# A change to a kernel

A Trainium2 kernel in Tile for eight cores. Each change is traced through the code before it is run; then its result is given, and at the end why.

## The inputs

From the reference program:

~~~python
D_MODEL = 1024
BATCH = 1
SEQ = 512
DEPTH = 1
GRID_W = 64
CTX_LEN = 256
RET_HEADS = 4
RET_QK = 128
RET_V = 256
RET_CHUNK = 128
RET_ROPE_BASE = 10000.0
MLA_HEADS = 8
MLA_NOPE = 64
MLA_ROPE = 32
MLA_V = 64
MLA_Q_RANK = 384
MLA_KV_RANK = 256
ROPE_BASE = 10000.0
Q_BLOCK = 128
D_FF = -(-8 * D_MODEL // (3 * 256)) * 256
IN_SPLITS = (RET_HEADS * RET_QK, RET_HEADS * RET_QK, RET_HEADS * RET_V, RET_HEADS * RET_V,
             MLA_Q_RANK, MLA_KV_RANK, MLA_ROPE, D_MODEL, D_MODEL)
IN_WIDTH = sum(IN_SPLITS)
LN_EPS = 1e-5
RMS_EPS = 1e-6
kernel_name = 'hybrid_retention_mla_prefix_dit_block'
_drawn_inputs = setup_float32
def setup_float32(seed: int = 0) -> dict:
    key = jax.random.key(0)
    ks = jax.random.split(key, 22)
    f32 = jnp.float32
    beta = (8.0 * DEPTH) ** -0.25
    def nrm(k, shape, scale):
        return jax.random.normal(k, shape, f32) * scale
    dec0 = jnp.log(jnp.exp2(5.0 + jnp.arange(RET_HEADS, dtype=f32)) - 1.0)
    return {
        'x': nrm(ks[0], (BATCH, SEQ, D_MODEL), 1.0),
        'c': nrm(ks[1], (BATCH, D_MODEL), 1.0),
        'ctx': nrm(ks[2], (BATCH, CTX_LEN, D_MODEL), 1.0),
        'c_ctx': nrm(ks[3], (D_MODEL,), 1.0),
        'w_ada': nrm(ks[4], (DEPTH, D_MODEL, 6 * D_MODEL), D_MODEL ** -0.5),
        'b_ada': nrm(ks[5], (DEPTH, 6 * D_MODEL), 0.02),
        'w_in': nrm(ks[6], (DEPTH, D_MODEL, IN_WIDTH), D_MODEL ** -0.5),
        'ret_decay_f': dec0 + nrm(ks[7], (DEPTH, RET_HEADS), 0.1),
        'ret_decay_b': dec0 + nrm(ks[8], (DEPTH, RET_HEADS), 0.1),
        'w_ret_o': nrm(ks[9], (DEPTH, RET_HEADS * RET_V, D_MODEL), beta * (RET_HEADS * RET_V) ** -0.5),
        'mla_q_norm': 1.0 + nrm(ks[10], (DEPTH, MLA_Q_RANK), 0.02),
        'w_uq': nrm(ks[11], (DEPTH, MLA_Q_RANK, MLA_HEADS * (MLA_NOPE + MLA_ROPE)), MLA_Q_RANK ** -0.5),
        'mla_kv_norm': 1.0 + nrm(ks[12], (DEPTH, MLA_KV_RANK), 0.02),
        'w_ukv': nrm(ks[13], (DEPTH, MLA_KV_RANK, MLA_HEADS * (MLA_NOPE + MLA_V)), MLA_KV_RANK ** -0.5),
        'w_mla_o': nrm(ks[14], (DEPTH, MLA_HEADS * MLA_V, D_MODEL), beta * (MLA_HEADS * MLA_V) ** -0.5),
        'w_out': nrm(ks[15], (DEPTH, D_MODEL, D_MODEL), beta * D_MODEL ** -0.5),
        'ln1_g': 1.0 + nrm(ks[16], (DEPTH, D_MODEL), 0.02),
        'ln1_b': nrm(ks[17], (DEPTH, D_MODEL), 0.02),
        'w_gu': nrm(ks[18], (DEPTH, D_MODEL, 2 * D_FF), D_MODEL ** -0.5),
        'w_down': nrm(ks[19], (DEPTH, D_FF, D_MODEL), beta * D_FF ** -0.5),
        'ln2_g': 1.0 + nrm(ks[20], (DEPTH, D_MODEL), 0.02),
        'ln2_b': nrm(ks[21], (DEPTH, D_MODEL), 0.02),
    }
def setup_float32(seed=0):
    import zlib
    import numpy as np
    out = dict(_drawn_inputs(seed))
    spreads = {}
    factors = {'ctx': 3.847,
     'b_ada': 3.48,
     'mla_q_norm': 8.0,
     'w_uq': 4.912,
     'mla_kv_norm': 8.0,
     'ln1_g': 2.773,
     'ln1_b': 2.757,
     'ln2_g': 2.942,
     'ln2_b': 2.748}
    for name, (base, spread) in spreads.items():
        noise = np.random.default_rng([zlib.crc32(name.encode()), seed]).standard_normal(out[name].shape)
        drawn = base * np.exp(spread * noise) if base else spread * noise
        out[name] = __import__('jax').numpy.asarray(drawn.astype(out[name].dtype))
    for name, factor in factors.items():
        out[name] = (out[name] * factor).astype(out[name].dtype)
    return out
def setup_inputs():
    return {k: jnp.asarray(v).astype(jnp.bfloat16) for k, v in setup_float32(0).items()}
~~~

## The kernel

This version passes the check below. Parts that the changes do not touch are left out, as marked.

~~~python
import numpy as np
import ml_dtypes
from concourse import mybir
import concourse.bass as bass
from concourse.kernels.custom_comms.operand import DstId, remote_transfer
from concourse.libnrt import PhysicalAddress, get_dma_mask_from_physical, logical_to_physical_core_id
BF = mybir.dt.bfloat16
F32 = mybir.dt.float32
HF = mybir.dt.float16
ACT = mybir.ActivationFunctionType
ALU = mybir.AluOpType
AX = mybir.AxisListType
C8 = ("core_a", "core_b", "hbm")
G8 = [list(range(8))]
ds = bass.ds
ALPHA = 2.0 ** 0.25
def input_shard_spec():
    return {"w_ada": (None, C8, None), "c": (None, C8), "c_ctx": (C8,)}
def _tables():
    bf = ml_dtypes.bfloat16
    t = {}
    t["ident"] = np.eye(128, dtype=np.float32).astype(bf)
# ... lines 23 to 58 left out
        cc = 128 * u + j
# ... lines 60 to 96 left out
def kernel(tc, ins, outs):
    nc = tc.nc
    T = {k: nc.inline_tensor(v, name="tb_" + k) for k, v in _tables().items()}
    V, S, PE, GP, SY = nc.vector, nc.scalar, nc.tensor, nc.gpsimd, nc.sync
    with tc.sbuf_pool(name="sb", bufs=1) as sb, tc.psum_pool(name="ps", bufs=8) as pp:
        tags = {"w1": "A", "pT": "B", "wdn": "A", "wdq": "B", "bc": "B", "wg": "C", "mf": "C", "kvc": "D", "sil": "D",
                "va": "E", "acts": "E", "xs": "F", "fd": "F", "dexp": "G", "ubd": "G", "wro": "Q", "o2": "Q", "dtm": "J", "ax": "J", "il": "H", "q1": "H", "rel": "I",
                "q2": "I", "rtab": "L", "axa": "L", "hc": "M", "xa": "M",
                "esq": "N", "tq": "N", "wuq": "O", "tt": "O", "wada": "P", "late": "P"}
        def T_(name, shape, dt=BF):
            return sb.tile(list(shape), dt, name=name, tag=tags.get(name, name))
        def PS(shape=(128, 512), dt=F32):
            return pp.tile(list(shape), dt, name="ps", tag="ps")
        def load(dst, src, gate=None, eng=SY):
            i = eng.dma_start(out=dst, in_=src)
            if gate is not None:
                tc.add_manual_dep(i.ins, gate.ins.name,
                                  mybir.DependencyInfo(mybir.DependencyClass.Sync, mybir.DependencyReason.DATA), reason="pace")
            return i
        dum = T_("dum", (128, 2), F32)
        V.memset(dum[:], 0.0)
        S.activation(out=dum[:], in_=dum[:], func=ACT.Silu)
# ... lines 119 to 122 left out
        load(ident[:], T["ident"][:, :])
        wada = T_("wada", (128, 6144))
        for i in range(2):
            load(wada[:, i * 1024:(i + 1) * 1024], ins["w_ada"][0, :, i * 1024:(i + 1) * 1024])
        ones = T_("ones", (128, 512))
        V.memset(ones[:], 1.0)
# ... lines 129 to 131 left out
        ada1r = T_("ada1r", (128, 8, 32), F32)
        ada2r = T_("ada2r", (128, 8, 32), F32)
        strx = T_("strx", (128, 2, 256))
        e2r = T_("e2r", (128, 8, 480), HF)
        retr = T_("retr", (128, 4, 512))
        mlr = T_("mlr", (128, 4, 256))
        zrv = T_("zrv", (128, 4, 512))
        tar = T_("tar", (128, 4, 512))
# ... lines 140 to 142 left out
        fin = T_("fin", (128, 2, 8, 256))
        recv = [ada1r, ada2r, strx, e2r, retr, mlr, zrv, tar, trr, str_, fr, fin]
        names = ["A1", "E2", "ST", "RT", "A2", "ML", "Z", "T", "TO", "F0", "F1", "N0", "N1", "E2L", "TOL"]
        ET = mybir.EngineType
        with tc.collective(replica_groups=G8, shared_outs=[r[:] for r in recv], sems=len(names)) as cc, \
                tc.manual_schedule(engines={ET.PE, ET.DVE, ET.Activation, ET.Pool}):
            sem = {n: cc.sems[i] for i, n in enumerate(names)}
            def bcast(name, dst, src):
                inc = cc.remote_dma_broadcast_einops(dst, src, remote_sem=sem[name], repeat="R p f -> S p R f")
                cc.wait_inc(sem[name], inc, acquire=[dst])
            def link(base, node, a, b):
                pa, pb = (logical_to_physical_core_id(base + r, node, trn_type="TRN2") for r in (a, b))
                return get_dma_mask_from_physical(pa, pb), pb
            def send(name, items, acquire, only=None, local=None):
                plans = {me: items(me) for me in range(8)}
                def count(base, node, me):
                    return sum(bin(link(base, node, s, me)[0]).count("1") for s in range(8) for it in plans[s] if it[0] == me)
                total = 0
                for arm in tc.SwitchCoreId([ET.Pool], n=512):
# ... lines 162 to 168 left out
                    if local is not None:
                        n_l = sum(bin(link(base, arm.node_id_4, me, r)[0]).count("1") for r, _, _ in plans[me])
                        cc.wait_inc(sem[name + "L"], n_l, acquire_for_writing=local, block_collective=True)
                    total = count(base, arm.node_id_4, me)
                    if only is not None and me == only:
# ... lines 174 to 176 left out
            def send_quad(*parts):
                for arm in tc.SwitchCoreId([ET.Pool], n=512):
                    me = arm.logical % 8
                    base = arm.logical - me
                    for name, items, _ in parts:
                        plan = items(me)
                        per = 16 // len(plan)
                        trs = []
                        for i, (r, dst, src) in enumerate(plan):
                            m, pd = link(base, arm.node_id_4, me, r)
                            mine = ((1 << per) - 1) << (i * per)
                            assert m & mine == mine
                            pa = PhysicalAddress.from_phys(pd, node_id=arm.node_id_4)
                            trs.append(remote_transfer(dst_ids=[DstId(rid=pa.rid, pnc=pa.pnc)], dma_engine_mask=mine, remote_sem=sem[name].sem, src=src, dst=dst))
                        cc.remote_dma_fused(trs)
                for name, _, acquire in parts:
                    cc.wait_inc(sem[name], 16, acquire=acquire)
            def quad(me):
                return [me - me % 4 + (me % 4 + i) % 4 for i in range(4)]
            decr = T_("decr", (128, 2))
            load(decr[:, 0:1], ins["ret_decay_f"][:, ds(g, 1)].partition_broadcast(128).rearrange("q a b -> q (a b)"), eng=S)
            load(decr[:, 1:2], ins["ret_decay_b"][:, ds(g, 1)].partition_broadcast(128).rearrange("q a b -> q (a b)"), eng=S)
            xs = T_("xs", (128, 2, 1024))
            load(xs[:], ins["x"][0].rearrange("(h t p) d -> p h t d", h=2, p=128)[:, ds(u, 1), :, :].rearrange("p a t d -> p (a t) d"))
            cs_ = T_("cs", (128, 1024))
            load(cs_[:], ins["ctx"][0][ds(u * 128, 128), :])
            vrow = T_("vrow", (69, 128))
            load(vrow[0:48, :], ins["b_ada"][0].rearrange("(k p) -> k p", p=128), eng=GP)
# ... lines 205 to 208 left out
            pc = T_("pc", (128, 76), F32)
            load(pc[:], T["pc"][:, :, :][ds(pid, 1), :, :].rearrange("a p f -> (a p) f"), eng=GP)
            half = T_("half", (128, 2), F32)
            GP.memset(half[:], -0.5)
            eps = T_("eps", (128, 1), F32)
            GP.memset(eps[:], 1e-5)
            def warm(n):
                w_ = PS()
                for _ in range(n):
                    PE.matmul(w_[:], lhsT=ones[:, 0:128], rhs=ones[:], start=True, stop=True)
            warm(6)
            p0 = PS((128, 2), BF)
            PE.transpose(p0[:], crow[:], ident[0:2, 0:2])
            sc = T_("sc", (128, 2), HF)
            S.activation(out=sc[:], in_=p0[:], func=ACT.Silu)
            warm(3)
            pa = PS((128, 16, 2))
            for j in range(16):
                PE.matmul(pa[:, j, :], lhsT=wada[:, j * 128:(j + 1) * 128], rhs=sc[:], start=True, stop=True)
            ada1 = T_("ada1", (128, 32), F32)
            gA1 = V.tensor_copy(out=ada1[:], in_=pa[:].rearrange("p j c -> p (j c)"))
            bcast("A1", ada1r[:], ada1[:])
            dec = T_("dec", (128, 2), F32)
            V.tensor_copy(out=dec[:], in_=decr[:])
# ... lines 233 to 239 left out
            rel = T_("rel", (128, 2, 256), F32)
            GP.iota(rel[:], pattern=[[-128, 2], [1, 256]], base=0, channel_multiplier=-1, allow_small_or_imprecise_dtypes=True)
            il = T_("il", (128, 2, 256), F32)
            GP.iota(il[:, 0, :], pattern=[[1, 256]], base=1, channel_multiplier=0, allow_small_or_imprecise_dtypes=True)
            GP.iota(il[:, 1, :], pattern=[[-1, 256]], base=256, channel_multiplier=0, allow_small_or_imprecise_dtypes=True)
            identh = T_("identh", (128, 128), HF)
            GP.tensor_copy(out=identh[:], in_=ident[:])
# ... lines 247 to 256 left out
            w1 = T_("w1", (128, 8, 768))
            load(w1[:, :, 128:256], w_in[:, :, ds(g * 128 + 512, 128)], gA1)
            load(w1[:, :, 0:128], w_in[:, :, ds(g * 128, 128)], gA1)
            rtab = T_("rtab", (128, 2, 512))
            load(rtab[:], T["rtab"][:, :, :, :][ds(u, 1), :, :, :].rearrange("a p c f -> (a p) c f"), gA1)
            perm = T_("perm", (128, 128))
            load(perm[:], T["perm"][:, :], gA1)
            load(w1[:, :, 256:512], w_in[:, :, ds(g * 256 + 1024, 256)], gA1)
            wuq = T_("wuq", (128, 3, 2, 128))
            wuqv = ins["w_uq"][0].rearrange("(c p) f -> p c f", p=128)
            for hh in range(2):
                load(wuq[:, :, hh, 0:96], wuqv[:, :, ds(g * 192 + hh * 96, 96)], gA1)
            wkv = T_("wkv", (128, 2, 2, 2, 64))
            load(wkv[:].rearrange("p c h a e -> p c (h a e)"), ins["w_ukv"][0].rearrange("(c p) f -> p c f", p=128)[:, :, ds(g * 256, 256)], gA1)
            qtab = T_("qtab", (128, 256), F32)
            load(qtab[64:128, :], T["qtab"][:, :, :][ds(u, 1), :, :].rearrange("a p f -> (a p) f"), gA1)
            px_ = []
            for kk in range(2):
# ... lines 275 to 290 left out
            mod = T_("mod", (128, 16, 2), F32)
            V.tensor_reduce(out=mod[:].rearrange("p j c -> p (j c)"), in_=ada1r[:].rearrange("p r f -> p f r"), axis=AX.X, op=ALU.add)
            V.tensor_tensor(out=mod[:], in0=mod[:], in1=vcol[:, 0:16].unsqueeze(2).broadcast_to([128, 16, 2]), op=ALU.add)
            V.tensor_scalar(out=mod[:, 8:16, :], in0=mod[:, 8:16, :], scalar1=1.0, scalar2=None, op0=ALU.add)
            hT = T_("hT", (128, 8, 256), HF)
            hc = T_("hc", (128, 8, 128), HF)
            hE = T_("hE", (128, 8, 96), HF)
            def modulate(dst, src, k, c):
                if k < 4:
                    V.tensor_scalar(out=dst, in0=src, scalar1=mod[:, 8 + k, c:c + 1], scalar2=mod[:, k, c:c + 1], op0=ALU.mult, op1=ALU.add)
                else:
                    S.activation(out=dst, in_=src, func=ACT.Identity, scale=mod[:, 8 + k, c:c + 1], bias=mod[:, k, c:c + 1])
            for k in (0, 4, 1, 5, 2, 6, 3, 7):
                modulate(hE[:, k, 0:64], px_[k // 4][:, k % 4, ds(g * 64, 64)], k, 0)
                modulate(hE[:, k, 64:96], pct[k // 4][:, k % 4, ds(g * 32, 32)], k, 1)
            for k in (0, 4, 1, 5, 2, 6, 3, 7):
                modulate(hT[:, k, :], px_[k // 4][:, k % 4, :], k, 0)
# ... lines 308 to 328 left out
            S.activation(out=esq[:, 0:384], in_=pe1[:], func=ACT.Square, accum_out=ess[:, 0:1])
            V.tensor_scalar(out=ess[:, 0:1], in0=ess[:, 0:1], scalar1=1.0 / 384, scalar2=1e-6, op0=ALU.mult, op1=ALU.add)
            S.activation(out=esq[:, 384:640], in_=pe2[:, 0:256], func=ACT.Square, accum_out=ess[:, 1:2])
            S.activation(out=dum[:], in_=dum[:], func=ACT.Exp)
            nd = T_("nd", (96, 672), HF)
            k1 = T_("k1", (96, 32), F32)
            k2 = T_("k2", (96, 32), F32)
            V.tensor_scalar(out=ess[:, 1:2], in0=ess[:, 1:2], scalar1=1.0 / 256, scalar2=1e-6, op0=ALU.mult, op1=ALU.add)
            GP.tensor_tensor(out=ess[:], in0=ess[:], in1=half[0:96, 0:2], op=ALU.pow)
            V.tensor_tensor(out=k1[:], in0=pe2[:, 256:288], in1=pc[0:96, 12:44], op=ALU.mult)
# ... lines 339 to 341 left out
            for s_ in range(2):
                V.tensor_tensor(out=k2v[:, :, s_, :], in0=ev[:, :, 1 - s_, :], in1=kv_[:, :, s_, :], op=ALU.mult)
            V.tensor_tensor(out=nd[:, 640:672], in0=k1[:], in1=k2[:], op=ALU.add)
            V.tensor_scalar(out=nd[:, 0:384], in0=pe1[:], scalar1=ess[:, 0:1], scalar2=None, op0=ALU.mult)
            S.activation(out=nd[:, 384:640], in_=pe2[:, 0:256], func=ACT.Identity, scale=ess[:, 1:2])
# ... lines 347 to 359 left out
            def e2items(me):
                out = []
                for r in [(me + i) % 8 for i in range(8)]:
                    same = r // 4 == me // 4
                    n = 480 if same else 288
                    out.append((r, e2r[:, me % 4 + (0 if same else 4), 0:n], e2s[:, 0:n]))
                return out
# ... lines 367 to 376 left out
            gK = V.tensor_tensor(out=kq1[:], in0=pqk[:].rearrange("p a b -> p (a b)"), in1=rtab[:, 0, :], op=ALU.mult)
            load(w1[:, :, 512:768], w_in[:, :, ds(g * 256 + 2048, 256)], gK)
            wg = T_("wg", (128, 8, 512))
            load(wg[:, :, 0:256], w_in[:, :, ds(g * 256 + 3744, 256)], gK)
            load(wg[:, :, 256:512], w_in[:, :, ds(g * 256 + 4768, 256)], gK)
            um = T_("um", (24, 14), F32)
            load(um[:], T["um"][:, :], gK)
            xq = T_("xq", (128, 2, 256))
            load(xq[:], ins["x"][0].rearrange("(h t p) d -> p h t d", h=2, p=128)[:, ds(u, 1), :, ds(g * 256, 256)].rearrange("p a t d -> p (a t) d"), gK)
            load(wada[:, 2048:4096], ins["w_ada"][0, :, 2048:4096], gK)
            pqk2 = PS()
            PE.matmul(pqk2[:], lhsT=perm[:], rhs=kb[:], start=True, stop=True)
            V.tensor_tensor(out=kq2[:], in0=pqk2[:], in1=rtab[:, 1, :], op=ALU.mult)
            kq = T_("kq", (128, 2, 256))
            V.tensor_tensor(out=kq[:].rearrange("p a b -> p (a b)"), in0=kq1[:], in1=kq2[:], op=ALU.add)
            for k in (0, 4, 1, 5, 2, 6, 3, 7):
                modulate(hc[:, k, :], pct[k // 4][:, k % 4, :], k, 1)
# ... lines 394 to 405 left out
            def vmm(t):
                for k in range(8):
                    PE.matmul(pvv[:, t, :], lhsT=hT[:, k, t * 128:(t + 1) * 128], rhs=w1[:, k, 256:512], start=k == 0, stop=k == 7)
# ... lines 409 to 420 left out
            for j in range(2):
                PE.matmul(pat_[:, j, :], lhsT=kq[:, 0, j * 128:(j + 1) * 128], rhs=kq[:, 1, :], start=True, stop=True)
            at = T_("at", (128, 2, 256))
            V.tensor_tensor(out=at[:].rearrange("p j i -> p (j i)"), in0=pat_[:].rearrange("p j i -> p (j i)"), in1=dm[:, 0:512], op=ALU.mult)
# ... lines 425 to 448 left out
            def kT_evac(hh):
                for nn in range(2):
                    S.copy(out=kTa[0:64, hh, nn * 384:(nn + 1) * 384], in_=pk[nn][64 * hh:64 * hh + 64, :])
                S.copy(out=kTa[64:96, hh, :].rearrange("p (r t) -> p r t", r=8), in_=e2r[64:96, :, 192:288])
            for hh in range(2):
                S.mul(out=qa[0:64, hh, :], in_=pq[hh][0:64, :], mul=96.0 ** -0.5)
            for hh in range(2):
                V.tensor_tensor(out=q1[64:96, hh, :], in0=pq[hh][64:96, :], in1=qtab[64:96, :], op=ALU.mult)
                V.tensor_tensor(out=q2[64:96, hh, :], in0=pq[hh][96:128, :], in1=qtab[96:128, :], op=ALU.mult)
                V.tensor_tensor(out=qa[64:96, hh, :], in0=q1[64:96, hh, :], in1=q2[64:96, hh, :], op=ALU.add)
            kT_evac(0)
            psp = PS((128, 2, 256))
            pso = PS((128, 2, 256))
            sts = T_("sts", (128, 2, 256))
            for d in range(2):
                for t in range(2):
                    PE.matmul(psp[:, d, :], lhsT=kd[:, 4 * d + 2 + t, :], rhs=vb[:, t, :], start=t == 0, stop=False)
                PE.matmul(psp[:, d, :], lhsT=kd[:, 4 * d + 1, :], rhs=vc[:], start=False, stop=True)
            gST = S.copy(out=sts[:], in_=psp[:])
            kT_evac(1)
            for d in range(2):
                PE.matmul(pso[:, d, :], lhsT=kd[:, 4 * d, :], rhs=vc[:], start=True, stop=True)
            send("ST", lambda me: [((me + 4) % 8, strx[:], sts[:])], [strx[:]])
            GP.tensor_tensor(out=qd[:], in0=kq[:, 1:2, :].broadcast_to([128, 2, 256]), in1=dm[:, 512:1024].rearrange("p (a b) -> p a b", a=2), op=ALU.mult)
            load(wada[:, 4096:6144], ins["w_ada"][0, :, 4096:6144], gST)
            wro = T_("wro", (128, 8, 256))
            load(wro[:], ins["w_ret_o"][0].rearrange("(k p) c -> p k c", p=128)[:, :, ds(g * 256, 256)], gST)
            wmo = T_("wmo", (128, 4, 256))
            load(wmo[:], ins["w_mla_o"][0].rearrange("(k p) c -> p k c", p=128)[:, :, ds(g * 256, 256)], gST)
            S.copy(out=sto[:], in_=pso[:])
            kvc = T_("kvc", (128, 2, 768), HF)
            for c in range(2):
                GP.tensor_copy(out=kvc[:, c, :].rearrange("p (r t) -> p r t", r=8), in_=e2r[:, :, c * 96:c * 96 + 96])
            gt = T_("gt", (128, 4, 256))
            pgs = {}
            def gate_mm(i, n0, n1):
                if i not in pgs:
                    pgs[i] = PS((128, 2, 256))
                for n in range(n0, n1):
                    dc, k = n // 8, n % 8
                    PE.matmul(pgs[i][:, dc, :], lhsT=wg[:, k, (i * 2 + dc) * 128:(i * 2 + dc + 1) * 128], rhs=hT[:, k, :], start=k == 0, stop=k == 7)
                if n1 == 16:
                    S.activation(out=gt[:, i * 2:i * 2 + 2, :], in_=pgs[i][:], func=ACT.Tanh, scale=0.5)
            mx = T_("mx", (128, 4, 2), F32)
            nm = T_("nm", (128, 4), F32)
            pT = T_("pT", (128, 2, 6, 256))
            gQ, gP = [], []
            def s_max(hh):
                for qt in range(2):
                    for nn in range(2):
                        psc = PS((128, 384))
                        PE.matmul(psc[:], lhsT=qa[0:96, hh, qt * 128:(qt + 1) * 128], rhs=kTa[0:96, hh, nn * 384:(nn + 1) * 384], start=True, stop=True)
                        V.tensor_reduce(out=mx[:, hh * 2 + qt, nn:nn + 1], in_=psc[:], axis=AX.X, op=ALU.max)
                hs = slice(hh * 2, hh * 2 + 2)
                V.tensor_tensor(out=nm[:, hs], in0=mx[:, hs, 0], in1=mx[:, hs, 1], op=ALU.max)
                V.tensor_scalar(out=zt[:, hs, 96], in0=nm[:, hs], scalar1=-1.0 / 64, scalar2=None, op0=ALU.mult)
                V.scalar_tensor_tensor(out=zt[:, hs, 97], in0=nm[:, hs], scalar=-1.0 / 64, in1=zt[:, hs, 96], op0=ALU.mult, op1=ALU.subtract)
            def s_row(hh):
                pz = PS((128, 2, 128))
                for i in range(2):
                    PE.matmul(pz[:, i, :], lhsT=zt[:, hh * 2 + i, :], rhs=ident[:], start=True, stop=True)
                gQ.append(S.copy(out=qa[96:98, hh, :], in_=pz[96:98, :, :].rearrange("p i q -> p (i q)")))
            def s_exp(hh):
                for kk in range(3):
                    psc = PS((128, 2, 256))
                    for j in range(2):
                        kt = kk * 2 + j
                        PE.matmul(psc[:, j, :], lhsT=kTa[0:98, hh, kt * 128:(kt + 1) * 128], rhs=qa[0:98, hh, :], start=True, stop=True)
                    gP.append(S.activation(out=pT[:, hh, kk * 2:kk * 2 + 2, :], in_=psc[:], func=ACT.Exp))
            wout = T_("wout", (128, 8, 256))
            load(wout[:], ins["w_out"][0].rearrange("(k p) c -> p k c", p=128)[:, :, ds(g * 256, 256)], gST)
            wgu = T_("wgu", (128, 8, 2, 704))
            wguv = ins["w_gu"][0].rearrange("(k p) c -> p k c", p=128)
            def load_wgu(k, gate):
                for ab in range(2):
                    load(wgu[:, k:k + 2, ab, :], wguv[:, k:k + 2, ds(g * 704 + 2816 * ab, 704)], gate)
            load_wgu(0, gST)
            psg = [PS((128, 256)) for _ in range(2)]
            sgt = T_("sgt", (128, 2, 256))
            def sgate(t):
                for k in range(8):
                    PE.matmul(psg[t][:], lhsT=hT[:, k, t * 128:(t + 1) * 128], rhs=w1[:, k, 512:768], start=k == 0, stop=k == 7)
                S.activation(out=sgt[:, t, :], in_=psg[t][:], func=ACT.Tanh, scale=0.5)
            def sgate_mul(t):
                V.scalar_tensor_tensor(out=sg[:, t, :], in0=sgt[:, t, :], scalar=1.0, in1=psg[t][:], op0=ALU.add, op1=ALU.mult)
            load_wgu(2, gST)
            sgate(0)
            po = [PS((128, 256)) for _ in range(2)]
            s_max(0)
            sgate(1)
            s_max(1)
            s_row(0)
            for it in range(2):
                for jc in range(2):
                    PE.matmul(po[it][:], lhsT=at[:, jc, it * 128:(it + 1) * 128], rhs=vb[:, jc, :], start=jc == 0, stop=False)
            s_exp(0)
            bst = T_("bst", (128, 2, 6), F32)
            bag = T_("bag", (128, 2, 2), F32)
            for it in range(2):
                for d in range(2):
                    PE.matmul(po[it][:], lhsT=qd[:, d, it * 128:(it + 1) * 128], rhs=sto[:, d, :], start=False, stop=False)
                for d in range(2):
                    PE.matmul(po[it][:], lhsT=qd[:, d, it * 128:(it + 1) * 128], rhs=strx[:, d, :], start=False, stop=d == 1)
            s_row(1)
            for it in range(2):
                V.bn_stats(out=bst[:, it, :], in_=po[it][:])
                V.bn_aggr(out=bag[:, it, :], in_=bst[:, it, :])
            pvms = []
            for kk in range(2):
                pvm = PS((128, 3, 2, 64))
                for j in range(3):
                    kt = kk * 3 + j
                    for c in range(2):
                        PE.matmul(pvm[:, j].rearrange("p h e -> p (h e)"), lhsT=kvc[:, c, kt * 128:(kt + 1) * 128], rhs=wkh[:, c, 1].rearrange("p h e -> p (h e)"), start=c == 0, stop=c == 1)
                pvms.append(pvm)
            s_exp(1)
            rs = T_("rs", (128, 2), F32)
            V.tensor_scalar(out=rs[:], in0=bag[:, :, 1], scalar1=4.0, scalar2=4e-5, op0=ALU.mult, op1=ALU.add)
            GP.tensor_tensor(out=rs[:], in0=rs[:], in1=half[:, 0:2], op=ALU.pow)
            for kk in range(2):
                S.copy(out=va[:, kk * 3:kk * 3 + 3, :, 0:64], in_=pvms[kk][:])
            ro = T_("ro", (128, 2, 256))
            rr = T_("rr", (128, 2, 256))
            sgate_mul(0)
            sgate_mul(1)
            for it in range(2):
                V.tensor_scalar(out=ro[:, it, :], in0=po[it][:], scalar1=bag[:, it, 0:1], scalar2=rs[:, it:it + 1], op0=ALU.subtract, op1=ALU.mult)
                V.tensor_tensor(out=rr[:, it, :], in0=ro[:, it, :], in1=sg[:, it, :], op=ALU.mult)
            S.activation(out=dum[:], in_=lg[:, 0:2], func=ACT.Silu)
            pm = PS((128, 4, 65))
            def pm_mm(hh):
                for qt in range(2):
                    for kt in range(6):
                        PE.matmul(pm[:, qt * 2 + hh, :], lhsT=pT[:, hh, kt, qt * 128:(qt + 1) * 128], rhs=va[:, kt, hh, :], start=kt == 0, stop=kt == 5)
            ptr = PS((128, 2, 256), BF)
            for it in range(2):
                for vv in range(2):
                    PE.transpose(ptr[:, vv, it * 128:(it + 1) * 128], rr[:, it, vv * 128:(vv + 1) * 128], ident[:])
            rets = T_("rets", (128, 512))
            gRT = V.tensor_copy(out=rets[:], in_=ptr[:].rearrange("p a b -> p (a b)"))
            pm_mm(0)
            pm_mm(1)
            gate_mm(0, 0, 4)
            rc = T_("rc", (128, 4), F32)
            V.reciprocal(out=rc[:], in_=pm[:, :, 64])
            om = T_("om", (128, 4, 64))
            V.tensor_tensor(out=om[:], in0=pm[:, :, 0:64], in1=rc[:].unsqueeze(2).broadcast_to([128, 4, 64]), op=ALU.mult)
            pmt = PS((128, 256), BF)
            for qt in range(2):
                PE.transpose(pmt[:, qt * 128:(qt + 1) * 128], om[:, qt * 2:qt * 2 + 2, :].rearrange("p h e -> p (h e)"), ident[:])
            mls = T_("mls", (128, 256))
            gML = V.tensor_copy(out=mls[:], in_=pmt[:])
            send_quad(("RT", lambda me: [(r, retr[:, me % 4, :], rets[:]) for r in quad(me)], [retr[:]]),
                      ("ML", lambda me: [(r, mlr[:, me % 4, :], mls[:]) for r in quad(me)], [mlr[:]]))
            pa2 = PS((128, 32))
            for j in range(32):
                PE.matmul(pa2[:, j:j + 1], lhsT=wada[:, 2048 + j * 128:2048 + (j + 1) * 128], rhs=sc[:, 0:1], start=True, stop=True)
            ada2 = T_("ada2", (128, 32), F32)
            gA2 = V.tensor_copy(out=ada2[:], in_=pa2[:])
            bcast("A2", ada2r[:], ada2[:])
            pace = T_("pace", (128, 2), F32)
            gY = GP.memset(pace[:, 1:2], 0.0)
            load_wgu(4, gY)
            load_wgu(6, gY)
            gate_mm(0, 4, 16)
            gate_mm(1, 0, 8)
            pzr = [PS((128, 256)) for _ in range(2)]
            zr = T_("zr", (128, 2, 256))
            for dc in range(2):
                if dc:
                    gate_mm(1, 8, 16)
                for k in range(8):
                    PE.matmul(pzr[dc][:], lhsT=wro[:, k, dc * 128:(dc + 1) * 128], rhs=retr[:, k // 2, (k % 2) * 256:(k % 2) * 256 + 256], start=k == 0, stop=k == 7)
                V.scalar_tensor_tensor(out=zr[:, dc, :], in0=gt[:, dc, :], scalar=1.0, in1=pzr[dc][:], op0=ALU.add, op1=ALU.mult)
            pzm = [PS((128, 256)) for _ in range(2)]
            zm = T_("zm", (128, 2, 256))
            zz = T_("zz", (128, 512))
            for dc in range(2):
                for k in range(4):
                    PE.matmul(pzm[dc][:], lhsT=wmo[:, k, dc * 128:(dc + 1) * 128], rhs=mlr[:, k, :], start=k == 0, stop=k == 3)
                V.scalar_tensor_tensor(out=zm[:, dc, :], in0=gt[:, 2 + dc, :], scalar=1.0, in1=pzm[dc][:], op0=ALU.add, op1=ALU.mult)
                gZ = V.tensor_tensor(out=zz[:, dc * 256:(dc + 1) * 256], in0=zr[:, dc, :], in1=zm[:, dc, :], op=ALU.add)
            m2 = T_("m2", (128, 32), F32)
            V.tensor_reduce(out=m2[:], in_=ada2r[:].rearrange("p r f -> p f r"), axis=AX.X, op=ALU.add)
            V.tensor_tensor(out=m2[:], in0=m2[:], in1=vcol[:, 16:48], op=ALU.add)
            own = T_("own", (128, 3, 2), F32)
            AB = T_("AB", (128, 2, 8), F32)
            V.scalar_tensor_tensor(out=AB[:, 0, :], in0=m2[:, 16:24], scalar=1.0, in1=vcol[:, 48:56], op0=ALU.add, op1=ALU.mult)
            V.tensor_scalar(out=own[:, 0, :], in0=m2[:, ds(g * 2, 2)], scalar1=0.5, scalar2=None, op0=ALU.mult)
            V.tensor_copy(out=own[:, 1, :], in_=AB[:, 0, ds(g * 2, 2)])
            V.tensor_tensor(out=own[:, 2, :], in0=own[:, 0, :], in1=own[:, 1, :], op=ALU.mult)
            g2c = T_("g2c", (128, 8))
            V.tensor_copy(out=g2c[:], in_=m2[:, 24:32])
            V.scalar_tensor_tensor(out=AB[:, 1, :], in0=m2[:, 16:24], scalar=1.0, in1=vcol[:, 56:64], op0=ALU.add, op1=ALU.mult)
            V.tensor_tensor(out=AB[:, 1, :], in0=AB[:, 1, :], in1=m2[:, 8:16], op=ALU.add)
            ABb = T_("ABb", (128, 8, 2))
            V.tensor_copy(out=ABb[:].rearrange("p k a -> p a k"), in_=AB[:])
            send_quad(("Z", lambda me: [(r, zrv[:, me % 4, :], zz[:]) for r in quad(me)], [zrv[:]]))
            gX = GP.memset(pace[:, 0:1], 0.0)
            wdn = T_("wdn", (128, 6, 1024))
            for f0, f1 in ((0, 2), (2, 4), (4, 5)):
                load(wdn[:, f0:f1, :], ins["w_down"][0, ds(g * 704 + f0 * 128, (f1 - f0) * 128), :].rearrange("(c p) d -> p c d", p=128), gX)
            load(wdn[0:64, 5, :], ins["w_down"][0, ds(g * 704 + 640, 64), :], gX)
            pxq = PS((128, 2, 256), BF)
            for dc in range(2):
                for t in range(2):
                    PE.transpose(pxq[:, dc, t * 128:(t + 1) * 128], xq[:, t, dc * 128:(dc + 1) * 128], ident[:])
            ax = T_("ax", (128, 2, 256), F32)
            S.mul(out=ax[:], in_=pxq[:], mul=ALPHA)
            late = T_("late", (128, 4096))
            g2b = late[:, 0:1024]
            for kk in range(2):
                pg = PS()
                for k in range(4):
                    PE.matmul(pg[:, k * 128:(k + 1) * 128], lhsT=g2c[:, kk * 4 + k:kk * 4 + k + 1].broadcast_to([128, 128]), rhs=ident[:], start=True, stop=True)
                S.copy(out=g2b[:, kk * 512:(kk + 1) * 512], in_=pg[:])
            axa = T_("axa", (128, 2, 256), F32)
            for dc in range(2):
                V.tensor_scalar(out=axa[:, dc, :], in0=ax[:, dc, :], scalar1=own[:, 1, dc:dc + 1], scalar2=None, op0=ALU.mult)
            wf5 = T_("wf5", (128, 8, 128))
            for ab in range(2):
                S.copy(out=wf5[:, :, 64 * ab:64 * ab + 64], in_=wgu[:, :, ab, 640:704])
            pu = PS((128, 12, 2))
            def col_sums(f0, f1):
                for f in range(f0, f1):
                    for ab in range(2 if f < 5 else 1):
                        for k in range(8):
                            PE.matmul(pu[:, f * 2 + ab, :], lhsT=wgu[:, k, ab, f * 128:f * 128 + 128] if f < 5 else wf5[:, k, :], rhs=ABb[:, k, :], start=k == 0, stop=k == 7)
            for f in range(5):
                warm(1 + f // 2)
                col_sums(f, f + 1)
            warm(2)
            py = [PS((128, 256)) for _ in range(2)]
            ta = T_("ta", (128, 512))
            for dc in range(2):
                for k in range(8):
                    PE.matmul(py[dc][:], lhsT=wout[:, k, dc * 128:(dc + 1) * 128], rhs=zrv[:, k // 2, (k % 2) * 256:(k % 2) * 256 + 256], start=k == 0, stop=k == 7)
                gT = V.scalar_tensor_tensor(out=ta[:, dc * 256:(dc + 1) * 256], in0=py[dc][:], scalar=own[:, 2, dc:dc + 1], in1=axa[:, dc, :], op0=ALU.mult, op1=ALU.add)
            tn = T_("tn", (128, 2, 256))
            for dc in range(2):
                V.scalar_tensor_tensor(out=tn[:, dc, :], in0=py[dc][:], scalar=own[:, 0, dc:dc + 1], in1=ax[:, dc, :], op0=ALU.mult, op1=ALU.add)
            tq = T_("tq", (128, 2, 256))
            S.activation(out=tq[:], in_=tn[:], func=ACT.Square)
            tt = T_("tt", (128, 4, 2, 2, 32))
            for dc in range(2):
                S.copy(out=tt[:, :, dc, :, :].rearrange("q g t p -> q g (t p)"), in_=tn[:, dc, :].rearrange("q (g f) -> q g f", g=4))
            warm(6)
            pss = PS((128, 2, 2))
            for t in range(2):
                for i, src in enumerate((tn, tq)):
                    for dc in range(2):
                        PE.matmul(pss[:, t, i:i + 1], lhsT=src[:, dc, t * 128:(t + 1) * 128], rhs=ones[:, 0:1], start=dc == 0, stop=dc == 1)
            sth = T_("sth", (128, 4), F32)
            gTO = V.tensor_copy(out=sth[:], in_=pss[:].rearrange("p t i -> p (t i)"))
            send_quad(("T", lambda me: [(r, tar[:, me % 4, :], ta[:]) for r in quad(me)], [tar[:]]),
                      ("TO", lambda me: [(r, str_[:, me % 4, :], sth[:]) for r in quad(me)]
                 + [(r, trr[:, me % 4, :], tt[:, r % 4].rearrange("q c t p -> q (c t p)")) for r in quad(me)], [str_[:], trr[:]]))
            bc = T_("bc", (128, 3072))
            for i, nme in enumerate(("ln1_g", "ln1_b")):
                load(bc[0:64, i * 1024:(i + 1) * 1024], ins[nme][0:1, :].partition_broadcast(64).rearrange("q a d -> q (a d)"), gTO)
            for j, nme in enumerate(("ln2_g", "ln2_b")):
                for i in range(4):
                    load(bc[32 * i:32 * i + 32, 2048 + 256 * j:2304 + 256 * j], ins[nme][0:1, 256 * i:256 * i + 256].partition_broadcast(32).rearrange("q a d -> q (a d)"), gTO)
# ... lines 712 to 721 left out
            def ffn1(f):
                if f == 5:
                    pf[5] = PS((128, 256))
                    for k in range(8):
                        PE.matmul(pf[5][:], lhsT=wf5[:, k, :], rhs=tar[:, k // 2, (k % 2) * 256:(k % 2) * 256 + 256], start=k == 0, stop=False)
                    return
                pf[f] = PS((128, 2, 256))
                for ab in range(2):
                    for k in range(8):
                        PE.matmul(pf[f][:, ab, :], lhsT=wgu[:, k, ab, f * 128:f * 128 + 128], rhs=tar[:, k // 2, (k % 2) * 256:(k % 2) * 256 + 256], start=(k == 0 and ab == 0), stop=False)
            st4 = T_("st4", (128, 2, 2), F32)
            mn = T_("mn", (128, 2), F32)
# ... lines 734 to 742 left out
            V.tensor_tensor(out=ubd[:], in0=put[:].unsqueeze(1).broadcast_to([24, 12, 128]), in1=um[:, 0:12].unsqueeze(2).broadcast_to([24, 12, 128]), op=ALU.mult)
            V.tensor_reduce(out=st4[:].rearrange("p t i -> p (t i)"), in_=str_[:].rearrange("p r f -> p f r"), axis=AX.X, op=ALU.add)
            V.tensor_scalar(out=mn[:], in0=st4[:, :, 0], scalar1=-1.0 / 1024, scalar2=None, op0=ALU.mult)
            V.tensor_scalar(out=va_[:], in0=st4[:, :, 1], scalar1=1.0 / 1024, scalar2=1e-5, op0=ALU.mult, op1=ALU.add)
            V.tensor_tensor(out=sd[:], in0=mn[:], in1=mn[:], op=ALU.mult)
            V.tensor_tensor(out=va_[:], in0=va_[:], in1=sd[:], op=ALU.subtract)
# ... lines 749 to 757 left out
            for t in range(2):
                PE.matmul(pmr[:, t * 128:(t + 1) * 128], lhsT=mrl[:, t].rearrange("p j a -> p (j a)"), rhs=ident[:], start=True, stop=True)
                for x_ in range(2):
                    PE.matmul(prs[:, t * 128:(t + 1) * 128], lhsT=rhl[:, x_, t:t + 1].broadcast_to([128, 128]), rhs=ident[:], start=x_ == 0, stop=x_ == 1)
# ... lines 762 to 768 left out
            def ffn1_close(f):
                m = 128 if f < 5 else 64
                if f == 5:
                    PE.matmul(pf[5][:], lhsT=ubd[:, 10, :], rhs=mr[:], start=False, stop=True)
                    for ab in range(2):
                        V.tensor_tensor(out=mf[0:64, 5, ab, :], in0=pf[5][64 * ab:64 * ab + 64], in1=rstd[64 * ab:64 * ab + 64], op=ALU.mult)
                else:
                    for ab in range(2):
                        PE.matmul(pf[f][:, ab, :], lhsT=ubd[:, f * 2 + ab, :], rhs=mr[:], start=False, stop=ab == 1)
                    V.tensor_tensor(out=mf[:, f], in0=pf[f][:], in1=rstd[:].unsqueeze(1).broadcast_to([128, 2, 256]), op=ALU.mult)
                S.activation(out=sil[0:m, f, :], in_=mf[0:m, f, 0, :], func=ACT.Silu)
            def ffn1_act(f):
                m = 128 if f < 5 else 64
                V.tensor_tensor(out=acts[0:m, f, :].rearrange("p (t m q) -> p m t q", t=2, m=4), in0=sil[0:m, f, :].rearrange("p (m t q) -> p m t q", t=2, m=4),
                                in1=mf[0:m, f, 1, :].rearrange("p (m t q) -> p m t q", t=2, m=4), op=ALU.mult)
# ... lines 784 to 790 left out
            def ffn2_mm(t, f0, f1):
                for dh in (1, 0):
                    if f0 == 0:
                        pd[t][dh] = PS()
                    for f in range(f0, f1):
                        m = 128 if f < 5 else 64
                        PE.matmul(pd[t][dh][:], lhsT=acts[0:m, f, t * 128:(t + 1) * 128], rhs=wdn[0:m, f, dh * 512:(dh + 1) * 512], start=f == 0, stop=f == 5)
            def ffn2(t):
                S.copy(out=fd[:, t, 512:1024], in_=pd[t][1][:])
                V.tensor_tensor(out=fd[:, t, 0:512], in0=pd[t][0][:], in1=g2b[:, 0:512], op=ALU.mult)
                send_quad(("F%d" % t, lambda me: [(r, fr[32 * (me % 4):32 * (me % 4) + 32, t, :], fd[32 * (r % 4):32 * (r % 4) + 32, t, :]) for r in quad(me)], [fr[:, t, :]]))
            pr = [None, None]
            pst = [None, None]
            def ln2x(t):
                pr[t] = PS((128, 256))
                for i in range(4):
                    PE.matmul(pr[t][:], lhsT=gx[:, 4 * t + i, :], rhs=xa[:, i * 256:i * 256 + 256], start=i == 0, stop=False)
            def ln2a(t):
                for i in range(4):
                    PE.matmul(pr[t][:], lhsT=gsel[:, i, :], rhs=fr[:, t, i * 256:i * 256 + 256], start=False, stop=i == 3)
                V.bn_stats(out=f2[:, t, :], in_=pr[t][:])
                V.bn_aggr(out=a2[:, t, 0:2], in_=f2[:, t])
                V.scalar_tensor_tensor(out=a2[:, t, 1:2], in0=a2[:, t, 0:1], scalar=a2[:, t, 0:1], in1=a2[:, t, 1:2], op0=ALU.mult, op1=ALU.add)
                pst[t] = PS((128, 2))
                PE.matmul(pst[t][:], lhsT=g4[:], rhs=a2[:, t, 0:2], start=True, stop=True)
            def ln2b(t):
                V.tensor_copy(out=a2[:, t, 2:4], in_=pst[t][:])
                V.scalar_tensor_tensor(out=r2[:, t, 0:1], in0=a2[:, t, 2:3], scalar=a2[:, t, 2:3], in1=a2[:, t, 3:4], op0=ALU.mult, op1=ALU.subtract)
                S.activation(out=r2[:, t, 1:2], in_=r2[:, t, 0:1], func=ACT.Sqrt, scale=-1.0, bias=eps[:])
                V.scalar_tensor_tensor(out=o1[:, t, :], in0=pr[t][:], scalar=a2[:, t, 2:3], in1=bc[:, 2048:2304], op0=ALU.subtract, op1=ALU.mult)
            def ln2c(t):
                V.reciprocal(out=r2[:, t, 0:1], in_=r2[:, t, 1:2])
                V.scalar_tensor_tensor(out=o2[:, t, :], in0=o1[:, t, :], scalar=r2[:, t, 0:1], in1=bc[:, 2304:2560], op0=ALU.mult, op1=ALU.add)
                send("N%d" % t, lambda me: [(0, fin[:, t, me, :], o2[:, t, :])], [fin[:, t]], only=0)
            def scale_wdn(f):
                m = 128 if f < 5 else 64
                GP.tensor_tensor(out=wdn[0:m, f, 512:1024], in0=wdn[0:m, f, 512:1024], in1=g2b[0:m, 512:1024], op=ALU.mult)
# ... lines 828 to 842 left out
            V.bn_aggr(out=fag[:], in_=fst[:])
            V.tensor_scalar(out=frs[:], in0=fag[:, 1:2], scalar1=1e-5, scalar2=None, op0=ALU.add)
            GP.tensor_tensor(out=frs[:], in0=frs[:], in1=half[0:64, 0:1], op=ALU.pow)
            for f in range(3, 6):
# ... lines 847 to 862 left out
            V.tensor_tensor(out=xn, in0=xn, in1=bc[0:64, 0:1024], op=ALU.mult)
            V.tensor_tensor(out=xa[:], in0=xn, in1=bc[0:64, 1024:2048], op=ALU.add)
            ffn2_mm(0, 0, 4)
            ffn2_mm(1, 0, 2)
# ... lines 867 to 884 left out
~~~

## The check

Each version is built for the chip and then run in the instruction-level simulator with its race detector on. The run must end, and the outputs must be finite and agree with the reference within bounds. A version can fail by a data race, a semaphore race, a deadlock, NaN or inf, wrong values, a read of memory that it has not written, or a refusal by the build. The simulator fills memory that was never written with NaN and refuses most reads of bytes that still belong to an earlier tile. Tile gives a tile its slot at its first write; tiles of one tag take their slots in the order in which the code first writes them, while other ready work may be reordered; a deadlock over slots is found when the kernel is built.

## Change 1, to the kernel above

~~~diff
--- before.py
+++ after.py
@@ -531,7 +531,7 @@
                 S.activation(out=sgt[:, t, :], in_=psg[t][:], func=ACT.Tanh, scale=0.5)
             def sgate_mul(t):
                 V.scalar_tensor_tensor(out=sg[:, t, :], in0=sgt[:, t, :], scalar=1.0, in1=psg[t][:], op0=ALU.add, op1=ALU.mult)
-            load_wgu(2, gST)
+            load(wgu[:, 2:4, 0, :], wguv[:, 2:4, ds(g * 704, 704)], gST)
             sgate(0)
             po = [PS((128, 256)) for _ in range(2)]
             s_max(0)
@@ -562,6 +562,10 @@
                         PE.matmul(pvm[:, j].rearrange("p h e -> p (h e)"), lhsT=kvc[:, c, kt * 128:(kt + 1) * 128], rhs=wkh[:, c, 1].rearrange("p h e -> p (h e)"), start=c == 0, stop=c == 1)
                 pvms.append(pvm)
             s_exp(1)
+            pa2 = PS((128, 32))
+            for j in range(32):
+                PE.matmul(pa2[:, j:j + 1], lhsT=wada[:, 2048 + j * 128:2048 + (j + 1) * 128], rhs=sc[:, 0:1], start=True, stop=True)
+            gate_mm(0, 0, 4)
             rs = T_("rs", (128, 2), F32)
             V.tensor_scalar(out=rs[:], in0=bag[:, :, 1], scalar1=4.0, scalar2=4e-5, op0=ALU.mult, op1=ALU.add)
             GP.tensor_tensor(out=rs[:], in0=rs[:], in1=half[:, 0:2], op=ALU.pow)
@@ -574,6 +578,10 @@
             for it in range(2):
                 V.tensor_scalar(out=ro[:, it, :], in0=po[it][:], scalar1=bag[:, it, 0:1], scalar2=rs[:, it:it + 1], op0=ALU.subtract, op1=ALU.mult)
                 V.tensor_tensor(out=rr[:, it, :], in0=ro[:, it, :], in1=sg[:, it, :], op=ALU.mult)
+                if it == 0:
+                    ada2 = T_("ada2", (128, 32), F32)
+                    gA2 = V.tensor_copy(out=ada2[:], in_=pa2[:])
+                    bcast("A2", ada2r[:], ada2[:])
             S.activation(out=dum[:], in_=lg[:, 0:2], func=ACT.Silu)
             pm = PS((128, 4, 65))
             def pm_mm(hh):
@@ -582,13 +590,15 @@
                         PE.matmul(pm[:, qt * 2 + hh, :], lhsT=pT[:, hh, kt, qt * 128:(qt + 1) * 128], rhs=va[:, kt, hh, :], start=kt == 0, stop=kt == 5)
             ptr = PS((128, 2, 256), BF)
             for it in range(2):
+                gate_mm(0, 4 + 2 * it, 6 + 2 * it)
                 for vv in range(2):
                     PE.transpose(ptr[:, vv, it * 128:(it + 1) * 128], rr[:, it, vv * 128:(vv + 1) * 128], ident[:])
             rets = T_("rets", (128, 512))
             gRT = V.tensor_copy(out=rets[:], in_=ptr[:].rearrange("p a b -> p (a b)"))
+            load(wgu[:, 2:4, 1, :], wguv[:, 2:4, ds(g * 704 + 2816, 704)], gRT)
             pm_mm(0)
             pm_mm(1)
-            gate_mm(0, 0, 4)
+            gate_mm(0, 8, 15)
             rc = T_("rc", (128, 4), F32)
             V.reciprocal(out=rc[:], in_=pm[:, :, 64])
             om = T_("om", (128, 4, 64))
@@ -600,34 +610,12 @@
             gML = V.tensor_copy(out=mls[:], in_=pmt[:])
             send_quad(("RT", lambda me: [(r, retr[:, me % 4, :], rets[:]) for r in quad(me)], [retr[:]]),
                       ("ML", lambda me: [(r, mlr[:, me % 4, :], mls[:]) for r in quad(me)], [mlr[:]]))
-            pa2 = PS((128, 32))
-            for j in range(32):
-                PE.matmul(pa2[:, j:j + 1], lhsT=wada[:, 2048 + j * 128:2048 + (j + 1) * 128], rhs=sc[:, 0:1], start=True, stop=True)
-            ada2 = T_("ada2", (128, 32), F32)
-            gA2 = V.tensor_copy(out=ada2[:], in_=pa2[:])
-            bcast("A2", ada2r[:], ada2[:])
             pace = T_("pace", (128, 2), F32)
             gY = GP.memset(pace[:, 1:2], 0.0)
             load_wgu(4, gY)
             load_wgu(6, gY)
-            gate_mm(0, 4, 16)
-            gate_mm(1, 0, 8)
-            pzr = [PS((128, 256)) for _ in range(2)]
-            zr = T_("zr", (128, 2, 256))
-            for dc in range(2):
-                if dc:
-                    gate_mm(1, 8, 16)
-                for k in range(8):
-                    PE.matmul(pzr[dc][:], lhsT=wro[:, k, dc * 128:(dc + 1) * 128], rhs=retr[:, k // 2, (k % 2) * 256:(k % 2) * 256 + 256], start=k == 0, stop=k == 7)
-                V.scalar_tensor_tensor(out=zr[:, dc, :], in0=gt[:, dc, :], scalar=1.0, in1=pzr[dc][:], op0=ALU.add, op1=ALU.mult)
-            pzm = [PS((128, 256)) for _ in range(2)]
-            zm = T_("zm", (128, 2, 256))
-            zz = T_("zz", (128, 512))
-            for dc in range(2):
-                for k in range(4):
-                    PE.matmul(pzm[dc][:], lhsT=wmo[:, k, dc * 128:(dc + 1) * 128], rhs=mlr[:, k, :], start=k == 0, stop=k == 3)
-                V.scalar_tensor_tensor(out=zm[:, dc, :], in0=gt[:, 2 + dc, :], scalar=1.0, in1=pzm[dc][:], op0=ALU.add, op1=ALU.mult)
-                gZ = V.tensor_tensor(out=zz[:, dc * 256:(dc + 1) * 256], in0=zr[:, dc, :], in1=zm[:, dc, :], op=ALU.add)
+            gate_mm(0, 15, 16)
+            gate_mm(1, 0, 16)
             m2 = T_("m2", (128, 32), F32)
             V.tensor_reduce(out=m2[:], in_=ada2r[:].rearrange("p r f -> p f r"), axis=AX.X, op=ALU.add)
             V.tensor_tensor(out=m2[:], in0=m2[:], in1=vcol[:, 16:48], op=ALU.add)
@@ -643,6 +631,20 @@
             V.tensor_tensor(out=AB[:, 1, :], in0=AB[:, 1, :], in1=m2[:, 8:16], op=ALU.add)
             ABb = T_("ABb", (128, 8, 2))
             V.tensor_copy(out=ABb[:].rearrange("p k a -> p a k"), in_=AB[:])
+            pzr = [PS((128, 256)) for _ in range(2)]
+            zr = T_("zr", (128, 2, 256))
+            for dc in range(2):
+                for k in range(8):
+                    PE.matmul(pzr[dc][:], lhsT=wro[:, k, dc * 128:(dc + 1) * 128], rhs=retr[:, k // 2, (k % 2) * 256:(k % 2) * 256 + 256], start=k == 0, stop=k == 7)
+                V.scalar_tensor_tensor(out=zr[:, dc, :], in0=gt[:, dc, :], scalar=1.0, in1=pzr[dc][:], op0=ALU.add, op1=ALU.mult)
+            pzm = [PS((128, 256)) for _ in range(2)]
+            zm = T_("zm", (128, 2, 256))
+            zz = T_("zz", (128, 512))
+            for dc in range(2):
+                for k in range(4):
+                    PE.matmul(pzm[dc][:], lhsT=wmo[:, k, dc * 128:(dc + 1) * 128], rhs=mlr[:, k, :], start=k == 0, stop=k == 3)
+                V.scalar_tensor_tensor(out=zm[:, dc, :], in0=gt[:, 2 + dc, :], scalar=1.0, in1=pzm[dc][:], op0=ALU.add, op1=ALU.mult)
+                gZ = V.tensor_tensor(out=zz[:, dc * 256:(dc + 1) * 256], in0=zr[:, dc, :], in1=zm[:, dc, :], op=ALU.add)
             send_quad(("Z", lambda me: [(r, zrv[:, me % 4, :], zz[:]) for r in quad(me)], [zrv[:]]))
             gX = GP.memset(pace[:, 0:1], 0.0)
             wdn = T_("wdn", (128, 6, 1024))
~~~

### Trace

1. The diff, hunk by hunk.
 - Hunk 1: `load_wgu(2, gST)` becomes one load of `wgu[:, 2:4, 0, :]`, still gated on `gST`.
 - Hunk 2: after `s_exp(1)`, PSUM tile `pa2` with its 32 matmuls over `wada[:, 2048:6144]`, then `gate_mm(0, 0, 4)`, which first writes `pgs[0]`. Tag `ps`, 8 slots.
 - Hunk 3: in the `ro`/`rr` loop, at `it == 0`, the copy into `ada2` and `bcast("A2", ...)`, semaphore A2.
 - Hunk 4: `gate_mm(0, 4 + 2 * it, 6 + 2 * it)` before the transposes of each `it`; the load of `wgu[:, 2:4, 1, :]` on `gRT`; `gate_mm(0, 8, 15)` after `pm_mm(1)`.
 - Hunk 5: the old `pa2`/`ada2`/A2 block and the `pzr`/`pzm` block leave; `gate_mm(0, 15, 16)` and `gate_mm(1, 0, 16)` remain.
 - Hunk 6: the `pzr`/`zr`/`pzm`/`zm`/`zz` block returns after `ABb`, before the Z send.

2. Is `wgu` still wholly written? D_FF is 11 * 256 = 2816. `load_wgu(2, ...)` wrote `ab = 0` from column g * 704 and `ab = 1` from g * 704 + 2816. The two new loads have these same sources and destinations, 2 * 704 elements per partition each. First readers are the `wf5` copies and `col_sums`, both later in the code, so the tracked dependency covers them. `gRT` is assigned on the line before the load that names it. `gRT` depends on `ptr`, `rr`, `sg`, `w1`, none of which needs a load issued after this one; the loads that follow wait on `gY`. The SP queue therefore holds nothing that `gRT` needs behind the gated load.

3. Does the `gate_mm` sequence cover 0 to 15 once? The calls for i = 0 are 0–3, 4–5, 6–7, 8–14, 15. The first trip, n = 0, has dc 0, k 0, `start` true. Trip n = 7 has k 7, `stop`. Trip n = 8 is dc 1, k 0, `start` true; n = 15 stops and `n1 == 16` issues the Tanh into `gt[:, 0:2, :]`. For i = 1 one call does all sixteen and writes `gt[:, 2:4, :]`.
   The tile is 2 * 256 * 4 = 2048 bytes, one bank. The start at n = 8 clears the bits of the dc 0 half, but per the Trainium skill (PSUM) only bits and no data are cleared. Dc 0 has stopped by then, and nothing accumulates there again. The transposes and `pm_mm` between the pieces write other tiles, which while live have other slots. The sums stay right.

4. Is there a slot cycle over the eight `ps` slots? The manual schedule keeps PE, DVE, ACT and Pool in code order. At `s_exp(1)` the live tiles are `psg[0]`, `psg[1]` (until `sgate_mul`), `po[0]`, `po[1]` (until `ro`) and `pvm` twice (until the `va` copies): six. The three `psc` tiles pass through the remaining two; the third waits for the exponential of the first.
   Then `pa2` needs a slot: the exponential of the second `psc` gives it. `pgs[0]` needs one: the exponential of the third gives it. Six plus `pa2` plus `pgs[0]` is eight, exactly full. Those exponentials stand on ACT before the `va` copies and depend on `qa`, `kTa` and earlier PE work only, so neither wait closes a circle.

5. Who frees a slot for `ptr`, the next tile written? `gate_mm(0, 4, 6)` writes a tile already placed. On DVE, `rs`, `sgate_mul(0)` and `sgate_mul(1)` need bn results of `po`, `sgt` and `psg`, all written by PE before `pa2`; they free two. The ACT `va` copies free two more. The `ada2` copy needs `pa2` only, and its matmuls precede on PE. So `ptr` and `pm` get slots with no later PE instruction involved. `pgs[0]` stays live across `pm` and `pmt`: `pgs[0]`, `ptr`, `pm`, `pmt` make four. Afterwards `pgs[1]`, two `pzr` and two `pzm` fit. The suspicion of a deadlock over slots closes here.

6. Are the operands of the earlier `pa2` ready? `wada` columns 2048–4095 load on `gK` and 4096–6143 on `gST`; both loads stand before `s_max(0)` in the code. `gST` is an ACT copy of `psp`, prior to all of this. `sc` is written long before. `wada` shares tag P with `late`, whose first write is still after `pa2`. The 32 one-column matmuls each start, and their columns are disjoint, so all of `pa2` is defined. `wg` is gated on `gK` and is loaded before the first `gate_mm`.

7. Does the earlier A2 broadcast race or hang? `ada2` is first written by the `V.tensor_copy` directly before `bcast`. `ada2` and `ada2r` have no shared tag, so no local overwrite of the source or older tile in the destination shows. Semaphore A2 has one broadcast and one `wait_inc` with `acquire=[dst]`, as before; no other increment uses the name.
   If the wait holds Pool, RT and ML are issued after it on every core. A core's A2 send needs `pa2` and, by DVE order, `ro[0]` and `rr[0]`: these need the `strx` exchange, whose send stands earlier, and the `rs` power, which stands on Pool before the broadcast. Nothing needed for A2 stands behind an A2 wait on any core, so no ring of cores arises. `ro[1]` and `rr[1]` follow on DVE and do not wait on Pool beyond that power.

8. DVE neighbours. `ada2` reads `pa2` while PE may write `pgs[0]`: two live tiles, two banks, so no collision of the kind the Trainium skill (PSUM) describes. PE writing a bank just freed by ACT's exponential is ordered by the slot release. The copy's operands, one fp32 PSUM input and one SBUF output on 128 partitions, are legal for VectorE.

9. The moved `pzr` block. `m2` now precedes `zr` on DVE and reads `ada2r` after the A2 acquire. `m2` to `ABb` need `vcol` and `ada2r`, nothing from `zr` or `zz`. On PE, `gate_mm(1, 0, 16)` comes before `pzr`; its Tanh is on ACT before `zm` reads `gt[:, 2 + dc, :]`. `retr` and `mlr` are acquired by the RT/ML waits issued earlier. `zz` is complete before the Z send names it. `zr`, `zm`, `zz` shapes are unchanged, and `wro` is still read before `o2` takes tag Q.

10. Left out: parts of `send`, and lines after `scale_wdn`; nothing moved is seen to hinge on them. `gA2`, `gZ`, `gRT` and `gML` remain defined under their names. No SBUF tile is added.

11. Weighing: no fault was found. The riskiest new access is the first write of `pgs[0]` at full PSUM occupancy, closed by the `gP.append(S.activation(... func=ACT.Exp))` reads that release the last `psc` slots without later PE work. Next is the A2 broadcast overtaking RT/ML, closed by its own semaphore and the same order on all cores. The forecast is a pass, with some doubt left for collective code not printed.

Verdict before the run: it passes the check (chance of passing: 88 in 100).

### Result

The version passed the check.

## Why change 1 passed

A near version failed with a data race:

~~~text
concourse.bass_interp.WorkerRaceCondition: Worker process crashed during simulation: 1 (exit code 1), 2 (exit code 1), 3 (exit code 1), 4 (exit code 1), 5 (exit code 1), 6 (exit code 1), 7 (exit code 1), 8 (exit code 1)
Worker 1 raised bass_rust.RaceCondition: Multi-core race on ada2r_121: prior op issued by core 1, current op issued by core 1 (detected on core 0)
WRITE(ada2r_121) without proper synchronization with prior op WRITE(ada2r_121) that updates collective_4_88 to 8, but this WRITE only waited on collective_4_88 >= 0.
[cut]
~~~

From that version to this one:

~~~diff
--- before.py
+++ after.py
@@ -583,6 +583,4 @@
                     gA2 = V.tensor_copy(out=ada2[:], in_=pa2[:])
                     bcast("A2", ada2r[:], ada2[:])
-                    gA2 = V.tensor_copy(out=ada2[:], in_=pa2[:])
-                    bcast("A2", ada2r[:], ada2[:])
             S.activation(out=dum[:], in_=lg[:, 0:2], func=ACT.Silu)
             pm = PS((128, 4, 65))
~~~

One place that an edit can break is the moved A2 exchange. The version runs `bcast("A2", ada2r[:], ada2[:])` at one place, under `if it == 0:`, and the later copy of that block is deleted. So each core pushes `ada2` into every `ada2r` once, on a semaphore that, in the printed lines, no other exchange uses. The read by `m2` waits through `acquire=[dst]`.

The near version issues the copy and `bcast` twice. Its message names two WRITEs of `ada2r_121`, both issued by core 1 and detected on core 0: one updates `collective_4_88` to 8, the other waited only for `>= 0`. The two deleted lines are the only difference between the versions, so the pair is those two pushes.

`cc.wait_inc` executes nothing here. It makes a core's own later accesses of its `ada2r` wait for the count, and does not hold core 1's second push until the first has landed on core 0. The message supplies the deciding rule: of two separate push instructions of one core, the second write to the same slice of a remote buffer needs proper synchronization with the first. With one push no such pair exists.

The simulator's pass says nothing of the chip; not run there.

The trace in hindsight. Forecast right; step 7 decided it: "Semaphore A2 has one broadcast and one `wait_inc` with `acquire=[dst]`" is exactly what the near version broke. No conclusion is false, but a detail of step 5 is: it counts `sgt` among what PE writes, while `S.activation` writes it in `sgate`, before the exponentials of `s_exp(1)` on ACT, so the slots are freed all the same. Recounted: `gate_mm(0, ...)` covers 0–3, 4–5, 6–7, 8–14, 15, sixteen in all; PSUM at `s_exp(1)` holds two `psg`, two `po`, two `pvm`, and with `pa2` and `pgs[0]` reaches eight.

Step 7's doubt whether the wait "holds Pool" is answered by the rule that this `wait_inc` executes nothing; the pass also settles, for the checker, the slot cycle of steps 4 and 5 and the `gRT` gate of step 2. Step 10's list of cuts is too short: lines before `send` and between `send` and `scale_wdn` are left out too. The cut parts of `send` stay undecided.

To carry over. When a remote broadcast is moved earlier, check that the old call is gone and that each core pushes into the destination once, because `wait_inc` with `acquire=` does not order a core's second push into a peer's buffer after its first.
